# A change to a kernel

A Trainium2 kernel in Tile. Each change is traced through the code before it is run; then its result is given, and at the end why.

## The reference

~~~python
import numpy as np
def setup_inputs():
    B, H, S = (2, 8, 2112)
    max_rel = 16
    return {'logits': np.random.randn(B, H, S, S).astype(np.float32), 'rel_bias': np.random.randn(H, 2 * max_rel + 1).astype(np.float32)}
def reference(logits, rel_bias):
    B, H, S, _ = logits.shape
    max_rel = 16
    pos = np.arange(S)
    rel = pos[:, None] - pos[None, :]
    rel_clipped = np.clip(rel, -max_rel, max_rel) + max_rel
    bias = rel_bias[:, rel_clipped].copy()
    logits = logits + bias[None, :, :, :]
    logits = logits - logits.max(axis=-1, keepdims=True)
    exp = np.exp(logits)
    return (exp / exp.sum(axis=-1, keepdims=True)).astype(np.float32)
import numpy as _np_drawn
_drawn = setup_inputs
def setup_inputs():
    _np_drawn.random.seed(92544728)
    return _drawn()
~~~

## The kernel

This version passes the check below.

~~~python
from contextlib import ExitStack
import concourse.bass as bass
import concourse.tile as tile
from concourse import bass_utils, mybir
from concourse._compat import with_exitstack
FP32 = mybir.dt.float32
INT32 = mybir.dt.int32
EXP = mybir.ActivationFunctionType.Exp
ALU = mybir.AluOpType
@with_exitstack
def kernel_body(
    ctx: ExitStack,
    tc: tile.TileContext,
    logits: bass.AP,
    rel_bias: bass.AP,
    out: bass.AP,
):
    nc = tc.nc
    P = 128
    B, H, S, S2 = logits.shape
    assert S == S2
    MR = 16
    W = 2 * MR + 1
    Q = P // (B * H)
    T = S // Q
    assert Q * B * H == P and T * Q == S and T % W == 0
    M = T // W
    R = 4
    PARTS = [(0, 2), (2, R)]
    BUFS = 6
    N = T // R
    assert N * R == T and N % BUFS == 0
    FW = S + T - 1
    NB = (FW - 2 * MR) // W
    assert NB * W + 2 * MR == FW
    RS = R * S
    const = ctx.enter_context(tc.tile_pool(name="const", bufs=1))
    F = const.tile([P, FW], FP32, tag="F", name="F")
    rbP = const.tile([P, W], FP32, tag="rbP", name="rbP")
    one = const.tile([P, 1], FP32, tag="one", name="one")
    L = [const.tile([P, RS], FP32, tag=f"L{u}", name=f"L{u}") for u in range(BUFS)]
    tot = [const.tile([P, R], FP32, tag=f"tot{u}", name=f"tot{u}") for u in range(BUFS)]
    qi, mm, qm, eq, lt, gt, rest = (
        L[BUFS - 1][:, NB * m : NB * (m + 1)] for m in range(7)
    )
    qi = qi.bitcast(INT32)
    mm = mm.bitcast(INT32)
    def rows(t, start, run=RS):
        return bass.AP(
            tensor=t.tensor, offset=t.offset + start * S, ap=[[T * S, P], [1, run]]
        )
    section = ctx.enter_context(tc.tile_critical(name="rows"))
    loaded = [nc.alloc_semaphore(f"loaded{u}") for u in range(BUFS)]
    stored = [nc.alloc_semaphore(f"stored{u}") for u in range(BUFS)]
    table = nc.alloc_semaphore("table")
    blocks_ready = nc.alloc_semaphore("blocks_ready")
    strip = nc.alloc_semaphore("strip")
    first = nc.alloc_semaphore("first")
    made = nc.alloc_semaphore("made")
    added = nc.alloc_semaphore("added")
    summed = nc.alloc_semaphore("summed")
    inverted = nc.alloc_semaphore("inverted")
    scaled = nc.alloc_semaphore("scaled")
    def take(eng, sem, v):
        eng.wait_ge(sem, v).then_inc(sem, -v)
    def load(eng, u, start):
        eng.dma_start(out=L[u][:], in_=rows(logits, start)).then_inc(loaded[u], 16)
    def store(eng, u, start):
        take(eng, scaled, 1)
        eng.dma_start(out=rows(out, start), in_=L[u][:]).then_inc(stored[u], 16)
    def reload(eng, u, start):
        take(eng, stored[u], 16)
        load(eng, u, start)
    def add(eng, u, r0, r1, start):
        x = L[u]
        x3 = bass.AP(
            tensor=x.tensor,
            offset=x.offset + (r1 - 1) * S,
            ap=[[list(x.ap[0])[0], P], [-S, r1 - r0], [1, S]],
        )
        F3 = bass.AP(
            tensor=F.tensor,
            offset=(F.offset + T - r1) - start,
            ap=[[list(F.ap[0])[0], P], [1, r1 - r0], [1, S]],
        )
        eng.tensor_tensor(out=x3, in0=x3, in1=F3, op=ALU.add).then_inc(added, 1)
    def exps(eng, u):
        for r0, r1 in PARTS:
            take(eng, added, 1)
            for i in range(r0, r1):
                x = L[u][:, i * S : (i + 1) * S]
                e = eng.activation(out=x, in_=x, func=EXP, accum_out=tot[u][:, i : i + 1])
            e.then_inc(summed, 1)
    def vec(eng, u, start, loads):
        eng.wait_ge(loaded[u], loads)
        for r0, r1 in PARTS:
            add(eng, u, r0, r1, start)
        for r0, r1 in PARTS:
            take(eng, summed, 1)
            t = tot[u][:, r0:r1]
            eng.reciprocal(out=t, in_=t).then_inc(inverted, 1)
            take(eng, inverted, 1)
            for i in range(r0, r1):
                x = L[u][:, i * S : (i + 1) * S]
                e = eng.tensor_scalar_mul(out=x, in0=x, scalar1=tot[u][:, i : i + 1])
        e.then_inc(scaled, 1)
    def passes(eng, n0, body):
        with eng.Fori(0, ((N - n0) // BUFS - 1) * 8 + 1, 8) as i:
            for n in range(n0, n0 + BUFS):
                body(n % BUFS, i * (BUFS * R // 8) + n * R, i * 2 + 16 * (n // BUFS + 1))
    def strip_of(eng):
        assert M * Q & (M * Q - 1) == 0
        low = rbP[:, W - 1 : W]
        high = rbP[:, 0:1]
        pitch = list(F.ap[0])[0]
        blocks = bass.AP(tensor=F.tensor, offset=F.offset + MR, ap=[[pitch, P], [W, NB], [1, W]])
        rev = bass.AP(
            tensor=rbP.tensor,
            offset=rbP.offset + W - 1,
            ap=[[list(rbP.ap[0])[0], P], [0, NB], [-1, W]],
        )
        def wide(t):
            return bass.AP(
                tensor=t.tensor, offset=t.offset, ap=[[list(t.ap[0])[0], P], [1, NB], [0, W]]
            )
        def step(ins):
            ins.then_inc(strip, 1)
            take(eng, strip, 1)
        take(eng, blocks_ready, 2)
        step(eng.tensor_single_scalar(out=qi, in_=qi, scalar=M * Q - 1, op=ALU.bitwise_and))
        step(eng.tensor_tensor(out=qm, in0=qi, in1=mm, op=ALU.subtract))
        for m, op in ((eq, ALU.is_equal), (lt, ALU.is_gt), (gt, ALU.is_lt)):
            step(eng.tensor_scalar(out=m, in0=qm, scalar1=0.0, scalar2=None, op0=op))
        take(eng, table, 16 * B)
        step(eng.tensor_scalar(out=rest, in0=lt, scalar1=low, scalar2=None, op0=ALU.mult))
        step(eng.tensor_copy(out=F[:, 0:MR], in_=low.to_broadcast([P, MR])))
        step(
            eng.scalar_tensor_tensor(
                out=rest, in0=gt, scalar=high, in1=rest, op0=ALU.mult, op1=ALU.add
            )
        )
        step(eng.tensor_copy(out=F[:, FW - MR : FW], in_=high.to_broadcast([P, MR])))
        step(eng.tensor_tensor(out=blocks, in0=wide(eq), in1=rev, op=ALU.mult))
        step(eng.tensor_tensor(out=blocks, in0=blocks, in1=wide(rest), op=ALU.add))
        eng.sem_inc(made, 1)
    def table_load(eng, bs):
        for b in bs:
            eng.dma_start(
                out=rbP[b * H * Q : (b + 1) * H * Q],
                in_=bass.AP(
                    tensor=rel_bias.tensor,
                    offset=rel_bias.offset,
                    ap=[[W, H], [0, Q], [1, W]],
                ),
            ).then_inc(table, 16)
    def row_load(eng, r0, m, sem):
        x = L[0]
        eng.dma_start(
            out=bass.AP(
                tensor=x.tensor,
                offset=x.offset + r0 * S,
                ap=[[list(x.ap[0])[0], P], [2 * S, m], [1, S]],
            ),
            in_=bass.AP(
                tensor=logits.tensor,
                offset=logits.offset + r0 * S,
                ap=[[T * S, P], [2 * S, m], [1, S]],
            ),
        ).then_inc(sem, 16)
    with nc.Block() as block:
        @block.sync
        def _(eng):
            row_load(eng, 0, 2, first)
            if R > 3:
                row_load(eng, 1, (R - 2) // 2, first)
            eng.wait_ge(loaded[BUFS - 2], 16)
            passes(eng, 0, lambda u, start, loads: store(eng, u, start))
            for n in range(BUFS):
                take(eng, stored[n], 16)
        @block.gpsimd
        def _(eng):
            row_load(eng, R - 1 if R > 3 else 1, 1, loaded[0])
            eng.iota(qi, pattern=[[0, NB]], base=0, channel_multiplier=M).then_inc(
                blocks_ready, 1
            )
            eng.iota(mm, pattern=[[1, NB]], base=1 - M, channel_multiplier=0).then_inc(
                blocks_ready, 1
            )
            for n in range(1, BUFS):
                if n == BUFS - 1:
                    take(eng, made, 1)
                load(eng, n, n * R)
            passes(eng, BUFS, lambda u, start, loads: reload(eng, u, start))
        @block.scalar
        def _(eng):
            table_load(eng, range(B))
            eng.activation(
                out=one, in_=nc.const_aps.tensor(0.0, [P, 1], FP32), func=EXP
            )
            passes(eng, 0, lambda u, start, loads: exps(eng, u))
        @block.vector
        def _(eng):
            strip_of(eng)
            take(eng, first, 16 * (R - 2))
            passes(eng, 0, lambda u, start, loads: vec(eng, u, start, loads))
_INS = ['logits', 'rel_bias']
_OUTS = [((2, 8, 2112, 2112), 'float32')]
def kernel(**inputs):
    import numpy as _np
    import concourse.bacc as _bacc
    import concourse.tile as _tile
    from concourse import mybir as _mybir
    from concourse.bass_utils import run_bass_kernel_spmd as _run
    nc = _bacc.Bacc("TRN2", target_bir_lowering=False, num_devices=1)
    arrays, args = {}, []
    for name in _INS:
        a = _np.ascontiguousarray(inputs[name])
        if a.dtype.kind in "iu":
            a = a.astype(_np.int64)
        arrays[f"in_{name}_dram"] = a
        args.append(nc.dram_tensor(f"in_{name}_dram", a.shape, _mybir.dt.from_np(a.dtype), kind="ExternalInput").ap())
    for i, (shape, dtype) in enumerate(_OUTS):
        dt = _mybir.dt.from_np(_np.dtype(dtype))
        args.append(nc.dram_tensor(f"out_{i}_dram", shape, dt, kind="ExternalOutput").ap())
    with _tile.TileContext(nc) as tc:
        kernel_body(tc, *args)
    r = _run(nc, [arrays], core_ids=[0])
    got = tuple(r.results[0][f"out_{i}_dram"] for i in range(len(_OUTS)))
    return got[0]
~~~

## The check

Each version is built for the chip and then run in the instruction-level simulator with its race detector on. The run must end, and the outputs must be finite and agree with the reference within bounds. A version can fail by a data race, a semaphore race, a deadlock, NaN or inf, wrong values, a read of memory that it has not written, or a refusal by the build. The simulator fills memory that was never written with NaN and refuses most reads of bytes that still belong to an earlier tile. Tile gives a tile its slot at its first write; tiles of one tag take their slots in the order in which the code first writes them, while other ready work may be reordered; a deadlock over slots is found when the kernel is built. The race detector takes semaphore waits and drains, with what follows from them, as order. Queue order serves between TensorE's matmuls and transposes, except in the row-tile case below; on another engine it does not order a compute instruction's write after an earlier compute instruction's read, whatever the distance. It also counts as data races, when nothing orders them, two engines on one PSUM bank and 32-partition quadrant, reads included; two matmuls from different row tiles of one tiling mode into one bank and quadrant; and two Pool instructions in which different Q7 cores both read or both write the same 16 partitions, the cores being counted from each operand's start partition. A wait on an engine's compute instruction covers its earlier compute instructions. Most reads of SBUF or PSUM bytes last written under another tensor's name are refused, padding included.

## Change 1, to the kernel above

~~~diff
--- before.py
+++ after.py
@@ -25,11 +25,11 @@
     T = S // Q
     assert Q * B * H == P and T * Q == S and T % W == 0
     M = T // W
-    R = 4
-    PARTS = [(0, 2), (2, R)]
-    BUFS = 6
+    R = 6
+    PARTS = [(0, 2), (2, 4), (4, R)]
+    BUFS = 4
     N = T // R
-    assert N * R == T and N % BUFS == 0
+    assert N * R == T and N % BUFS == 0 and R % 2 == 0
     FW = S + T - 1
     NB = (FW - 2 * MR) // W
     assert NB * W + 2 * MR == FW
@@ -170,16 +170,15 @@
     with nc.Block() as block:
         @block.sync
         def _(eng):
-            row_load(eng, 0, 2, first)
-            if R > 3:
-                row_load(eng, 1, (R - 2) // 2, first)
+            row_load(eng, 0, R // 2, first)
+            row_load(eng, 1, R // 2 - 1, first)
             eng.wait_ge(loaded[BUFS - 2], 16)
             passes(eng, 0, lambda u, start, loads: store(eng, u, start))
             for n in range(BUFS):
                 take(eng, stored[n], 16)
         @block.gpsimd
         def _(eng):
-            row_load(eng, R - 1 if R > 3 else 1, 1, loaded[0])
+            row_load(eng, R - 1, 1, loaded[0])
             eng.iota(qi, pattern=[[0, NB]], base=0, channel_multiplier=M).then_inc(
                 blocks_ready, 1
             )
@@ -201,7 +200,7 @@
         @block.vector
         def _(eng):
             strip_of(eng)
-            take(eng, first, 16 * (R - 2))
+            take(eng, first, 32)
             passes(eng, 0, lambda u, start, loads: vec(eng, u, start, loads))
 _INS = ['logits', 'rel_bias']
 _OUTS = [((2, 8, 2112, 2112), 'float32')]
~~~

### Trace

1. The hunks, in order.
   - Constants: `R` 4 to 6, `PARTS` to three pairs, `BUFS` 6 to 4. This touches shapes of `L`, `tot`, scratch slot, loop strides and counts of `added`, `summed`, `inverted`.
   - Assert: adds `R % 2 == 0`.
   - Sync: two `row_load` calls into `L[0]`, on `first`, with new row counts; the following wait on `loaded[BUFS - 2]` now names `loaded[2]`.
   - Gpsimd: `row_load(eng, R - 1, 1, loaded[0])`.
   - Vector: `take(eng, first, 32)`.

2. Shapes. B=2, H=8, S=2112 give Q=8, T=264, W=33, M=8. N=264/6=44, 6*44=264, 44%4=0, and 6 is even. FW=2375, NB=2343/33=71, 71*33+32=2375. Every assert holds.

3. Space. One `L` is 6*2112*4=50688 bytes; four take 202752, equal to the former six of 33792. `F` is 9500, at most 9504 padded; `rbP` 132 pads to 160; `one` takes 32; four `tot` of 24 bytes pad to 32 each, 128. The sum is 212576, against about 208 KiB in the Trainium skill's SBUF page. The `tot` tiles number two fewer than before, so the total shrinks by 64 bytes. It fits.

4. Does the loop arithmetic stay exact? `i * (BUFS * R // 8)` has 24//8=3 with no remainder. For n0=0 the bound is (11-1)*8+1=81, so i=0,8,...,80, eleven trips. Trip 0: starts 0, 6, 12, 18. Trip 5 (i=40): 120 to 138. Trip 10 (i=80): 240 to 258, and 258+6=264. `loads` is 2i+16: 16, 96, 176. For n0=4 the bound is 73, ten trips, n=4..7, starts 24 to 42 first and 240 to 258 last. All 264 row positions are covered once.

5. Is each row of `L[0]` loaded? `row_load(eng, 0, R // 2, first)` writes rows 0, 2, 4; `row_load(eng, 1, R // 2 - 1, first)` writes rows 1, 3; gpsimd writes row 5. The furthest end of the strided writes is 4S+S=5S, inside 6S. The rows are disjoint, so the three DMAs need no mutual order. Two DMAs give `first` 32, and `take(eng, first, 32)` needs both in full, which is what the Trainium skill's DMA page demands: only the full increment says data landed. Row 5 is covered by `eng.wait_ge(loaded[u], loads)` with 16.

6. Do the add patterns stay in bounds? `x3` starts at row r1-1 and steps -S over two rows, so each pair covers r0 and r1-1. `F3` starts at T-r1-start: highest 264-2=262, ending at 262+1+2111=2374, the last column of 2375; lowest 264-6-258=0. Row r reads from T-1-(start+r) in each pair, so the bias is aligned. The number of dynamic adds in a trip is 4*3=12, as 6*2=12 was.

7. Does a third part upset the counting semaphores? In `vec`, three adds raise `added` up to 3 while `exps` takes one at a time. Only vector raises it, in issue order: the k-th take cannot pass before k increments, and the k-th increment is part k. Scalar raises `summed` once per part on its last activation, which covers the row before it; vector takes three. The adds for the next slot come after all three takes of `summed`, so both counters have been paid off and no tile's count mixes with another's. `inverted` is raised and taken within vector, part by part.

8. Could parts collide on memory? While vector scales rows 0 and 1 and inverts `tot` columns 0:2, scalar may be on rows 2 to 5 and columns 2 to 5: disjoint. `tot` has R=6 columns, matching indices 0..5, each written by its `accum_out` before `reciprocal` reads it through `summed`. Single `scaled` sits on the last multiply of the last pair, after the loop, and covers all six rows for the store.

9. Does the shorter ring of four leave a reuse unordered? Store of slot u waits `scaled`; reload waits `stored[u]` 16, so DMA reading finishes before overwriting. Vector waits for the new `loaded[u]` before touching slot u again. That chain also orders a later `reciprocal` write to `tot[u]` after the earlier multiplies' reads. Scalar's new `accum_out` writes follow `added`, raised by a vector instruction behind those multiplies. Closed.

10. Scratch. qi to rest now lie in `L[3]`, 7*71=497 columns of 12672. Gpsimd issues both iotas, then loads n=1, n=2, and at n=3 `if n == BUFS - 1` takes `made`. Vector raises `made` after every strip step has been taken, so the load lands after the last scratch access. `blocks_ready` 2 covers both iotas before vector reads.

11. Could this hang? Sync waits for `loaded[2]` 16, raised by a load gpsimd issues before `take(eng, made, 1)`, so nothing depends on sync's stores there. Vector needs `table` from scalar, `first` from sync's row loads, issued ahead of that wait. In the steady state gpsimd reloads slots 0,1,2,3 in the order sync stores them. No cycle appears.

12. Do the closing `take(eng, stored[n], 16)` calls steal from gpsimd? Each slot has 11 stores and 10 reloads. The eleventh store waits on `scaled`, hence on `loaded[u]` 176, hence on the tenth reload and its take. Only the eleventh increment remains for sync. Closed.

13. DMA legality. A full row is 12672 contiguous elements, 50688 bytes per partition, under the 64 KiB row length the DMA page warns about; 128 partitions lead the pattern, and descriptors per engine are few. The strided `row_load` steps 4224 elements inside the partition.

14. Weighing: nothing stays open. The riskiest new access is vector's first add on the six rows of `L[0]` brought by three DMAs on two semaphores; `take(eng, first, 32)` with `wait_ge(loaded[u], loads)` closes it. The forecast is a pass.

Verdict before the run: it passes the check (chance of passing: 94 in 100).

### Result

The version passed the check.

## Why change 1 passed

A near version deadlocked:

~~~text
DeadlockException: Deadlock detected!
simulate(): machine quiescent with 5 timeline(s) still parked — deadlock:
  The program has branches, so an instruction said to be still to come may never run.
  Core 0: DVE is stuck at I-195 (EventSemaphore, just after kernel.py:144): first (Sem111) is 32 and must be >= 64. Everything found on this core that adds to it has run; SP I-75 (DMACopy, kernel.py:158) is the last in program order.
  Core 0: PE is stuck at I-290 (EventSemaphore): barrier_Pool_Activation_PE_DVE_SP_release (Sem97) is 0 and must be >= 1. PL I-297 (EventSemaphore) would add 4, but comes 17 instructions after I-110, where PL is stuck; 2 more instructions would add to it.
[cut]
~~~

From that version to this one:

~~~diff
--- before.py
+++ after.py
@@ -30,5 +30,5 @@
     BUFS = 4
     N = T // R
-    assert N * R == T and N % BUFS == 0
+    assert N * R == T and N % BUFS == 0 and R % 2 == 0
     FW = S + T - 1
     NB = (FW - 2 * MR) // W
@@ -171,7 +171,6 @@
         @block.sync
         def _(eng):
-            row_load(eng, 0, 2, first)
-            if R > 3:
-                row_load(eng, 1, (R - 2) // 2, first)
+            row_load(eng, 0, R // 2, first)
+            row_load(eng, 1, R // 2 - 1, first)
             eng.wait_ge(loaded[BUFS - 2], 16)
             passes(eng, 0, lambda u, start, loads: store(eng, u, start))
@@ -180,5 +179,5 @@
         @block.gpsimd
         def _(eng):
-            row_load(eng, R - 1 if R > 3 else 1, 1, loaded[0])
+            row_load(eng, R - 1, 1, loaded[0])
             eng.iota(qi, pattern=[[0, NB]], base=0, channel_multiplier=M).then_inc(
                 blocks_ready, 1
@@ -202,5 +201,5 @@
         def _(eng):
             strip_of(eng)
-            take(eng, first, 16 * (R - 2))
+            take(eng, first, 32)
             passes(eng, 0, lambda u, start, loads: vec(eng, u, start, loads))
 _INS = ['logits', 'rel_bias']
~~~

The place most easily broken is the first slot, whose six rows arrive by three DMAs on two semaphores. `row_load(eng, 0, R // 2, first)` brings rows 0, 2, 4 and `row_load(eng, 1, R // 2 - 1, first)` rows 1, 3. Row 5 comes on `loaded[0]`. Two DMAs of 16 give 32, exactly what `take(eng, first, 32)` asks.

The near version kept `16 * (R - 2)`, which is 64 at R = 6, while still issuing two DMAs on `first`. Its message says so: `first (Sem111) is 32 and must be >= 64`, with everything that adds to it already run. The other parked engines, such as PE at the block barrier, follow from that. Its `row_load(eng, 0, 2, first)` and `row_load(eng, 1, (R - 2) // 2, first)` bring rows 0, 2 and 1, 3, so row 4 is never loaded; that fault behind the hang was not run.

In the kernel before the change R = 4 made the same lines agree: `16 * (R - 2)` is 32, and rows 0, 2 and 1 from sync with row 3 from gpsimd are all of them.

The deciding rule comes from the code and the message: a wait must not exceed the increments that reach it. The Trainium skill's DMA page adds that each DMA counts 16 and only the full count means landed data.

The trace in hindsight. Step 5 decided it: it recounted the rows as 0, 2, 4, then 1, 3, then 5, and matched two DMAs to `take(eng, first, 32)`. The recounts agree: 212576 bytes against about 208 KiB, eleven trips of `i` up to 80, a last `loads` of 176, `F3` columns from 0 to 2374, and 497 scratch columns in `L[3]`. The simulator run agrees that the three-part counters of step 7, the scratch gating of step 10 and the closing takes of step 12 neither hang nor race there. A run on a chip was not made.

To carry over. When a row count per tile changes, recount both the rows each partial load brings and the semaphore total those loads raise. A wait written as a formula in that count may have matched the number of DMAs only at the old value.
